# A change to a kernel

A Trainium2 kernel in raw Bass. Each change is traced through the code before it is run; then its result is given, and at the end why.

## The inputs

From the reference program:

~~~python
D_MODEL = 1024
BATCH = 1
SEQ = 256
DEPTH = 2
SSM_GROUPS = 32
SSM_GROUP_CH = 16
SSM_WIDTH = SSM_GROUPS * SSM_GROUP_CH
SSM_STATE = 64
DT_MIN = 0.001
DT_MAX = 0.1
N_HEADS = 8
HEAD_DIM = 64
ATTN_WIDTH = N_HEADS * HEAD_DIM
MOBA_BLOCK = 256
MOBA_TOPK = 3
Q_BLOCK = 128
ROPE_THETA = 10000.0
D_IN = SSM_WIDTH + 3 * ATTN_WIDTH + 2 * D_MODEL
N_GROUPS = 4
EXPERTS_PER_GROUP = 8
N_EXPERTS = N_GROUPS * EXPERTS_PER_GROUP
EXPERT_TOPK = 2
D_EXPERT = 512
EXPERT_ROWS = 256
NORM_EPS = 1e-6
kernel_name = "hybrid_s5_moba_hmoe_trunk"
~~~

The reference program's inputs, by name, type and shape:

~~~text
x: float32 [1, 256, 1024]
norm1_g: float32 [2, 1024]
w_in: float32 [2, 1024, 4096]
ssm_a_re: float32 [2, 32, 64]
ssm_a_im: float32 [2, 32, 64]
ssm_log_dt: float32 [2, 32]
ssm_b_re: float32 [2, 32, 64, 16]
ssm_b_im: float32 [2, 32, 64, 16]
ssm_c_re: float32 [2, 32, 16, 64]
ssm_c_im: float32 [2, 32, 16, 64]
ssm_d: float32 [2, 512]
w_glu: float32 [2, 512, 2048]
q_norm_g: float32 [2, 64]
k_norm_g: float32 [2, 64]
w_attn: float32 [2, 512, 1024]
w_out: float32 [2, 1024, 1024]
norm2_g: float32 [2, 1024]
router_w_group: float32 [2, 1024, 4]
router_b_group: float32 [2, 4]
router_w_expert: float32 [2, 1024, 32]
router_b_expert: float32 [2, 32]
w_gate_up: float32 [2, 32, 1024, 1024]
w_down: float32 [2, 32, 512, 1024]
~~~

## The kernel

This version passes the check below. Parts that the changes do not touch are left out, as marked.

~~~python
import math
from contextlib import ExitStack
import numpy as np
import concourse.bass as bass
from concourse import mybir
F32 = mybir.dt.float32
I32 = mybir.dt.int32
U32 = mybir.dt.uint32
ALU = mybir.AluOpType
ACT = mybir.ActivationFunctionType
AX = mybir.AxisListType
P = 128
DEPTH = 2
D = 1024
SEQ = 256
NT = SEQ // P
# ... lines 17 to 19 left out
TILES = GROUPS * NSTATE // P
QUADS = TILES // 4
HALF = SEQ // 2
TW = HALF + 1
# ... lines 24 to 35 left out
EXTRA = SEQ // SLOTS
# ... lines 37 to 60 left out
def constants():
    c = np.zeros((P, N_CONST), np.float32)
    def put(name, value):
        a, b = CONST[name]
        c[:, a:b] = value
    row = np.arange(P)[:, None]
# ... lines 67 to 72 left out
    ang = np.arange(SEQ, dtype=np.float32)[:, None] * inv[None, :]
# ... lines 74 to 92 left out
class Counted:
    def __init__(self, start, per):
        self.start, self.per, self.n = start, per, 0
    def add(self):
        self.n += 1
    def value(self):
        return self.start + self.n
    def next(self):
        self.add()
        return self.value()
    def close(self):
        assert self.n == self.per, (self.n, self.per)
def trunk(nc, x, norm1_g, w_in, ssm_a_re, ssm_a_im, ssm_log_dt, ssm_b_re, ssm_b_im, ssm_c_re, ssm_c_im,
# ... lines 106 to 110 left out
    per, ahead = {}, {}
    def signal(name, times=1, start=0):
        sem = ctx.enter_context(nc.semaphore(name))
        per[sem.name], ahead[sem.name] = times, start
        return sem
    def at(sem, rnd, k):
        return rnd * per[sem.name] + k + ahead[sem.name]
    def counted(sem, rnd):
        return Counted(at(sem, rnd, 0), per[sem.name])
    ps = ctx.enter_context(nc.psum_tensor("ps", [P, 8, 512], F32))[:]
    xs = sb("xs", NT * D).rearrange("p (t d) -> p t d", t=NT)
    hT_all = sb("hT", KC * SEQ)
# ... lines 123 to 190 left out
    pre = a_(2048).rearrange("p (v i t) -> p v i t", v=4, i=4)
# ... lines 192 to 201 left out
    rms_inv = vtok_cols[:, 0:SEQ]
    exp_tmp = a_(128).rearrange("p (m n) -> p m n", m=4)
    one = a_(48).rearrange("p (m n) -> p m n", m=3)
# ... lines 205 to 219 left out
    b_lhs_cols = a_(2048)
    c_lhs_cols = a_(1536)
    cosT = a_(TILES * TW).rearrange("p (i t) -> p i t", i=TILES)
    sinT = a_(TILES * TW).rearrange("p (i t) -> p i t", i=TILES)
    edge = a_(32).rearrange("p (q r i) -> p q r i", q=QUADS, r=2)
    b_lhs = b_lhs_cols.rearrange("p (r o q s) -> p r o q s", r=2, o=2, q=QUADS)
    c_lhs = c_lhs_cols.rearrange("p (v q s) -> p v q s", v=3, q=QUADS)
    b_raw = b_lhs_cols[:, 0:512].rearrange("p (r i h) -> p r i h", r=2, i=TILES)
    c_raw = b_lhs_cols[:, 512:1024].rearrange("p (r q s) -> p r q s", r=2, q=QUADS)
    a_ = region(10 * SLOT + 3 * D)
    xT = xs.rearrange("p t (h c s) -> p t h c s", h=2, c=4)[:, :, 0]
    ybuf = xs.rearrange("p t (h n) -> p t h n", h=2)[:, :, 1]
    back = route_cols.rearrange("p (t s) -> p t s", t=NT)
    match = a_(256)
    pick = match
    backT = a_(256).rearrange("p (t s) -> p t s", t=NT)
    act_buf = rope_cols
    ffT = a_(512).rearrange("p (c s) -> p c s", c=4)
    x_rows = hT_all.rearrange("p (t k q) -> p t k q", t=NT, k=KC)
    x_cols = xs.rearrange("p t (q k) -> p t k q", k=KC)
    act_rows = ffT
    a_ = region(7 * SLOT)
    ov_sel = a_(OV_BLOCKS * NJ).rearrange("p (b j) -> p b j", b=OV_BLOCKS)
    ov_tmp = a_(OV_BLOCKS * NJ).rearrange("p (b j) -> p b j", b=OV_BLOCKS)
    ov_on, ov_cum, ov_v = a_(NJ), a_(NJ), a_(NJ)
    ov_at = a_(OV_BLOCKS)
    const_in, x_in = signal("const_in", 16), signal("x_in", 32)
    layer_in = signal("layer_in", 5 * 16)
    rows_in, setup_in, dt_in = signal("rows_in", 5 * 16), signal("setup_in", 6 * 16), signal("dt_in", 16)
    first_u = [signal(f"first_u{i}", 16) for i in range(2)]
    front_loads = [3, 3, 3, 2, 0, 0, 0, 0, 0, 1, 1]
    unit_loads = [UNITS // 2 + 3, UNITS + 2, UNITS + 1, UNITS, UNITS, UNITS - 1, UNITS - 1, UNITS - 1, UNITS - 2, UNITS // 2, 2]
    landed = [signal(f"landed{i}", 16 * (front_loads[i] + unit_loads[i])) for i in range(RING + 2)]
    tail_in = [signal(f"tail_in{n}", TRIO * 16) for n in range(7)]
    freed = signal("freed", 3)
    ov_landed = signal("ov_landed", 16 * 6 * OV_PAIRS)
    front_used = signal("front_used", FRONT_USES)
    unit_used = signal("unit_used", UNIT_STEPS, UNIT_STEPS)
    ov_used = signal("ov_used", 3 * OV_PAIRS, 1)
    stored = signal("stored", 64)
    act_order, std_ready, rstd_ready = signal("act_order"), signal("std_ready"), signal("rstd_ready", 2)
    x_turned, x_act, x_dve, router_ready = signal("x_turned", 4), signal("x_act", 3), signal("x_dve", 2), signal("router_ready")
    mid_std, mid_rstd = signal("mid_std", 2), signal("mid_rstd", 2)
    diag_ready, hT_mm, spread_mm, spread, hT_ready = signal("diag_ready", 2), signal("hT_mm", 4), signal("spread_mm"), signal("spread"), signal("hT_ready", 8)
    u_mm, uT_ready, k_mm = (signal(n) for n in ("u_mm", "uT_ready", "k_mm"))
    q_raw, k_raw, v_raw = (signal(n, 2) for n in ("q_raw", "k_raw", "v_raw"))
    rope_ready, qk_sq, qk_ss, qk_std = signal("rope_ready"), signal("qk_sq", 4), signal("qk_ss", 2), signal("qk_std", 2)
    qk_inv = signal("qk_inv", 2)
    q_roped, k_roped = signal("q_roped", 2), signal("k_roped", 2)
    qk_turned, qT_ready, kT_ready = signal("qk_turned", 2), signal("qT_ready", 2), signal("kT_ready", 2)
    scored, maxed, exped = signal("scored", 3), signal("maxed", 3), signal("exped", 16)
    p_turned, pT_ready, pv_done, o_ready = signal("p_turned", 3), signal("pT_ready", 6), signal("pv_done", 3), signal("o_ready", 3)
    o_turned, oT_ready = signal("o_turned"), signal("oT_ready", 2)
    bu_done, scanned, rotated, carried = signal("bu_done", 8), signal("scanned", 8), signal("rotated", 32), signal("carried", 4)
    saved, y_square = signal("saved", 4), signal("y_square", 16)
    y_done, y_ready, gelu_in, gelu_tanh, z_ready = (signal(n, 16 if n == "gelu_tanh" else 8) for n in ("y_done", "y_ready", "gelu_in", "gelu_tanh", "z_ready"))
    gate_mm, gate_out = signal("gate_mm", 6), signal("gate_out", 8)
    glu_mm, glu_tanh, glu_out = signal("glu_mm", 3), signal("glu_tanh", 4), signal("glu_out", 4)
    ya_mm, mixed = signal("ya_mm", 3), signal("mixed", 4)
    mixT_mm, mixT_act, mixT_dve = signal("mixT_mm", 4), signal("mixT_act", 2), signal("mixT_dve", 2)
    wo_done, x_mid, x_sum, x_new = signal("wo_done", 3), signal("x_mid", 4), signal("x_sum", 4), [signal(f"x_new{t}", 2) for t in range(NT)]
    vec_mm, vec_ready = signal("vec_mm"), signal("vec_ready")
    turn_ready, one_ready, turns_ready, tables_ready = signal("turn_ready"), signal("one_ready", 2), signal("turns_ready", 2), signal("tables_ready")
    sin_ready, half_ready = signal("sin_ready", 2), signal("half_ready", 2)
    f_ready, expanded = signal("f_ready"), signal("expanded", 4)
    bt_mm, ct_mm, b_ready, c_ready = signal("bt_mm"), signal("ct_mm"), signal("b_ready", 4), signal("c_ready", 3)
    logits_mm, group_max, group_exp, top_diff, top_exp = (signal(n, k) for n, k in (
        ("logits_mm", NT), ("group_max", 1), ("group_exp", 2), ("top_diff", 1), ("top_exp", 1)))
    assigned = signal("assigned", NT)
    pos_mm, routed, ov_listed = (signal(n) for n in ("pos_mm", "routed", "ov_listed"))
    spared = signal("spared", 2)
    x_rows_ready = signal("x_rows_ready", 2)
    dve_layer, dve_list = signal("dve_layer", 194), signal("dve_list", 25)
    settled = signal("settled")
    pool_layer = signal("pool_layer", 31)
    def pair_signals(prefix, pairs, gathers):
        s = {}
        s["match"] = signal(prefix + "match", gathers)
        for n in ("gathered", "xT"):
            s[n] = signal(prefix + n, 2 * gathers)
        for n in ("back", "tanh", "silu", "h", "ffT_mm", "backT_mm", "ffT", "backT", "y0_mm", "y0", "y1"):
            s[n] = signal(prefix + n, pairs)
        return s
    main, over = pair_signals("m_", UNITS, UNITS), pair_signals("ov_", OV_PAIRS, OV_PAIRS + 2)
    Y_BANK = (2, 2, 2, 2, 2, 2, 2, 7)
    GATE_BANK = (0, 1, 0, 1, 0, 3, 3, 3)
    GLU_BANK = (4, 6, 4, 6)
    WO_BANK = (4, 6)
    LOGIT_BANK = (4, 0)
    def wide(ap, axis, shape):
        return ap.unsqueeze(axis).to_broadcast([P] + list(shape))
    win_d = w_in.rearrange("l (k p) n -> l p k n", p=P)
    wattn_d = w_attn.rearrange("l (k p) n -> l p k n", p=P)
    wglu_d = w_glu.rearrange("l (k p) n -> l p k n", p=P)
    wout_d = w_out.rearrange("l (k p) n -> l p k n", p=P)
    wgu_d = w_gate_up.rearrange("l e (p k) n -> (l e) p k n", p=P)
    wdn_d = w_down.rearrange("l e (p k) n -> (l e) p k n", p=P)
    U0, V0, GS, GA = 0, D, 2 * D, 3 * D
    def flat(ap):
        return ap.rearrange("o p c n -> (o p) c n")
    def expert_part(index, i):
        if i >= 2 * TRIO:
            return flat(wdn_d[bass.ds(index, 1)])
        return flat(wgu_d[bass.ds(index, 1), :, 4 * (i // TRIO):4 * (i // TRIO) + 4, :])
    block = ctx.enter_context(nc.Block())
    @block.sync
    def _(sp):
        sp.dma_start(const("ident"), consts[:, 0:P]).then_inc(x_in, 16)
        sp.dma_start(xs, x.rearrange("o (t p) d -> p (o t) d", p=P)).then_inc(x_in, 16)
        for l in range(DEPTH):
            one_layer = bass.ds(l, 1)
            def load_rows(i, w, k, c):
                sp.dma_start(wide_slot(i), flat(w[one_layer, :, k:k + 4, c:c + D])).then_inc(landed[i], 16)
            def load_glu(i, k):
                sp.dma_start(slot_cols(i).rearrange("p (k n) -> p k n", k=2),
                             flat(wglu_d[one_layer, :, k:k + 2, :])).then_inc(landed[i], 16)
            def load_layer(dst, src):
                sp.dma_start(dst, src).then_inc(layer_in, 16)
            def load_expert(i, index):
                sp.dma_start(wide_slot(i), expert_part(index, i)).then_inc(landed[i], 16)
            def load_setup(dst, src):
                sp.dma_start(dst, src).then_inc(setup_in, 16)
            if l:
                sp.wait_ge(unit_used, at(unit_used, l, -2))
            if l:
                load_rows(0, win_d, 0, U0)
# ... lines 346 to 405 left out
            for n, (part, a, b) in enumerate(((0, 0, 1), (0, 1, 2), (0, 2, 4), (1, 0, 2), (1, 2, 4))):
                if n in (0, 1, 3):
                    sp.wait_ge(freed, at(freed, l, (1, 2, 0, 3)[n]))
                else:
                    sp.wait_ge(unit_used, at(unit_used, l, part + 1))
# ... lines 411 to 413 left out
                for e, index in ((1, duo + 1 if part else second + 1), (0, duo if part else second), (2, second + 2)):
                    load_piece(TRIO * part + e, index, a, 3 if n == 2 and e == 1 else b, landed[TRIO * part + e])
# ... lines 416 to 422 left out
            for part in (1, 2):
                sp.wait_ge(unit_used, at(unit_used, l, 4 + part))
                sp.sem_inc(settled, 1)
                for e in range(2):
                    load_expert(TRIO * part + e, second + e)
            def load_unit(u, home):
                first = l * EXPERTS + (u - 1) * TRIO
                sp.dma_start(wide_slot(home), expert_part(first, 0)).then_inc(landed[home], 16)
                for part in range(3):
                    sp.wait_ge(unit_used, at(unit_used, l, u * 3 + (part - 2)))
                    sp.sem_inc(settled, 1)
                    for e in range(TRIO):
                        if part or e:
                            load_expert(TRIO * part + e, first + e)
# ... lines 437 to 444 left out
            most = sp.value_load(ov_flag[0:1, 0:1], min_val=0, max_val=SEQ)
            with sp.If(most > 0):
# ... lines 447 to 451 left out
                with sp.Fori(0, OV_PAIRS) as i:
                    sp.wait_ge(ov_used, at(ov_used, l, i * 3))
                    for e in range(2):
                        expert = sp.value_load(ov_ids[0:1, bass.ds(i * 2 + e, 1)], min_val=0, max_val=EXPERTS - 1)
                        for part in range(3):
                            slot = TRIO * part + e
# ... lines 458 to 467 left out
            for part in (1, 2):
                sp.wait_ge(unit_used, at(unit_used, l, 3 * (UNITS - 2) + part + 1))
                sp.sem_inc(settled, 1)
                for n, (a, b) in enumerate(((0, 2), (2, 3), (3, 4))):
                    if part == 2 and n == 2:
                        break
                    for e in range(TRIO):
                        load_piece(TRIO * part + e, last + e, a, b, tail_in[3 * part - 3 + n])
            for half in range(2):
                c = slice(512 * half, 512 * half + 512)
# ... lines 478 to 480 left out
        for half in range(2):
            c = slice(512 * half, 512 * half + 512)
# ... lines 483 to 487 left out
    def _(pe):
        def norm(n):
            for k in range(KC):
# ... lines 491 to 495 left out
                for t in range(NT):
                    mm = pe.transpose(ps[:, k // 2, (k % 2) * SEQ + t * P:(k % 2) * SEQ + (t + 1) * P],
# ... lines 498 to 521 left out
            mm.then_inc(ct_mm, 1)
        pe.sem_inc(unit_used, ahead[unit_used.name])
        pe.sem_inc(ov_used, ahead[ov_used.name])
        pe.wait_ge(x_in, 32)
        norm(0)
        setup_vectors(0)
        for l in range(DEPTH):
            def weights(i, turn):
                pe.wait_ge(landed[i], at(landed[i], l, 16 * (turn + 1)))
            def project_u():
                for k in range(KC):
                    pe.wait_ge(hT_ready, at(hT_ready, l, k + 1))
                    if k % 4 == 0 and l:
                        weights(k // 4, 0)
                    elif k % 4 == 0:
                        pe.wait_ge(first_u[k // 4], 16)
                    for c in range(4):
                        mm = pe.matmul(ps[:, 4 + c // 2, (c % 2) * SEQ:(c % 2 + 1) * SEQ],
                                       wide_slot(k // 4)[:, k % 4, c * P:(c + 1) * P], hT[:, k],
                                       start=(k == 0 and c % 2 == 0), stop=(k == KC - 1), skip_group_check=True)
                mm.then_inc(u_mm, 1)
            def spread_rms():
                pe.wait_ge(diag_ready, at(diag_ready, l, 2))
                for t in range(NT):
                    mm = pe.matmul(ps[:, 6, t * P:(t + 1) * P], const("ones"), diag[:, t], start=True, stop=True)
                mm.then_inc(spread_mm, 1)
            def project_qk(which):
                if which == "q":
                    pe.wait_ge(hT_ready, at(hT_ready, l, KC))
                bank, slot, col = {"q": (0, 0, 512), "k": (2, 2, 0)}[which]
                for k in range(KC):
                    if k % 4 == 0:
                        weights(slot + k // 4, 0)
                    for t in range(NT):
                        mm = pe.matmul(ps[:, bank + t], hT[:, k, t * P:(t + 1) * P],
                                       wide_slot(slot + k // 4)[:, k % 4, col:col + 512], start=(k == 0), stop=(k == KC - 1))
                mm.then_inc(k_mm if which == "k" else front_used, 1)
            def project_v(t):
                if t == 0:
                    pe.wait_ge(uT_ready, at(uT_ready, l, 1))
                    pe.wait_ge(vec_ready, at(vec_ready, l, 1))
                for k in range(KC):
                    mm = pe.matmul(ps[:, 6 + t], hT[:, k, t * P:(t + 1) * P], wide_slot(2 + k // 4)[:, k % 4, 512:D],
                                   start=(k == 0), stop=(k == KC - 1))
                if t == NT - 1:
                    mm.then_inc(front_used, 1)
            def scan_input(k):
                half, q = divmod(k, 4)
                if k == 0:
                    pe.wait_ge(uT_ready, at(uT_ready, l, 1))
                if k == 0:
                    pe.wait_ge(b_ready, at(b_ready, l, 4))
                if k == 1:
                    pe.wait_ge(v_raw, at(v_raw, l, 2))
                if k >= 2:
# ... lines 577 to 583 stand in the diff
                mm.then_inc(bu_done, 1)
            def scan_output(k):
                q = k % 4
                if k == 0:
                    pe.wait_ge(c_ready, at(c_ready, l, 3))
                if 1 <= k < 7:
                    pe.wait_ge(y_ready, at(y_ready, l, k))
                pe.wait_ge(rotated, at(rotated, l, 4 * (k + 1)))
                for v in range(4):
                    for j in range(4):
                        mm = pe.matmul(ps[32 * j:32 * j + 32, Y_BANK[k], 0:P],
                                       c_lhs[:, (0, 1, 2, 2)[v], q, 32 * j:32 * j + 32], post[:, v, j],
                                       start=(v == 0), stop=(v == 3), skip_group_check=True)
                mm.then_inc(y_done, 1)
            def turn_heads(w):
                if w == 0:
                    pe.wait_ge(q_roped, at(q_roped, l, 2))
                    pe.wait_ge(gate_out, at(gate_out, l, 5))
                else:
                    pe.wait_ge(k_roped, at(k_roped, l, 2))
                    pe.wait_ge(qT_ready, at(qT_ready, l, 2))
                for t in range(NT):
                    for c in range(4):
                        mm = pe.transpose(ps[:, c // 2, (c % 2) * SEQ + t * P:(c % 2) * SEQ + (t + 1) * P],
                                          raw[:, 2 * w + t, c * P:(c + 1) * P], const("ident"))
                mm.then_inc(qk_turned, 1)
            BATCH = [(0, range(0, 8)), (1, range(0, 4)), (1, range(4, 8))]
            def bank(b):
                return (0, 2, 0)[b]
            def scores(b):
                tile, heads = BATCH[b]
                n = P * (tile + 1)
                if b == 0:
                    pe.wait_ge(gate_out, at(gate_out, l, 5))
                    pe.wait_ge(qT_ready, at(qT_ready, l, 2))
                    pe.wait_ge(kT_ready, at(kT_ready, l, 2))
                if b == 1:
                    pe.wait_ge(y_ready, at(y_ready, l, 7))
                    pe.wait_ge(gate_out, at(gate_out, l, 8))
                if b == 2:
                    pe.wait_ge(o_ready, at(o_ready, l, 1))
                for i, h in enumerate(heads):
                    r = slice(64 * (h % 2), 64 * (h % 2) + 64)
                    mm = pe.matmul(ps[:, bank(b) + h % 2, (i // 2) * n:(i // 2 + 1) * n],
                                   qT[r, h // 2, tile * P:(tile + 1) * P], kT[r, h // 2, 0:n], start=True, stop=True)
                mm.then_inc(scored, 1)
            def turn_probs(b):
                pe.wait_ge(exped, at(exped, l, (8, 12, 16)[b]))
                for j in range(8):
                    mm = pe.transpose(ps[:, bank(b) + j // 4, (j % 4) * P:(j % 4 + 1) * P], probs[:, j * P:(j + 1) * P],
# ... lines 634 to 637 left out
                pe.wait_ge(pT_ready, at(pT_ready, l, 2 * (b + 1)))
                for i, h in enumerate(heads):
                    s = (h % 2) * (len(heads) // 2) + i // 2
                    for c in range(tile + 1):
                        j = s * (tile + 1) + c
                        mm = pe.matmul(ps[:, bank(b), i * HD:(i + 1) * HD], probs[:, j * P:(j + 1) * P],
                                       vtok[:, c, h * HD:(h + 1) * HD], start=(c == 0), stop=(c == tile))
                mm.then_inc(pv_done, 1)
            def turn_attention():
                pe.wait_ge(o_ready, at(o_ready, l, 3))
                for t in range(NT):
                    for c in range(4):
                        mm = pe.transpose(ps[:, 2 + c // 2, (c % 2) * SEQ + t * P:(c % 2) * SEQ + (t + 1) * P],
                                          attn[:, t, c * P:(c + 1) * P], const("ident"))
                mm.then_inc(o_turned, 1)
            def gate(j, ks=range(KC)):
                of_attention, u = divmod(j, 4)
                t, half = divmod(u, 2)
                slot = 2 * of_attention
                if u == 0:
                    weights(slot, 1)
                    weights(slot + 1, 1)
                if 0 in ks:
                    if j < 2:
                        pe.wait_ge(b_ready, at(b_ready, l, 4))
                    elif j < 5:
                        pe.wait_ge(gate_out, at(gate_out, l, j - 1))
                    elif j == 5:
                        pe.wait_ge(c_ready, at(c_ready, l, 3))
                    else:
                        pe.wait_ge(gate_out, at(gate_out, l, j))
                for k in ks:
                    mm = pe.matmul(ps[:, GATE_BANK[j]], hT[:, k, t * P:(t + 1) * P],
                                   wide_slot(slot + k // 4)[:, k % 4, 512 * half:512 * half + 512],
                                   start=(k == 0), stop=(k == KC - 1))
                if KC - 1 in ks:
                    mm.then_inc(front_used if u == 3 else gate_mm, 1)
            def attention_project(u):
                t, half = divmod(u, 2)
                if u == 0:
                    pe.wait_ge(oT_ready, at(oT_ready, l, 2))
                    weights(2, 2)
                if u >= 2:
                    pe.wait_ge(mixed, at(mixed, l, u - 1))
                for c in range(4):
                    mm = pe.matmul(ps[:, u % 2], oT[:, c, t * P:(t + 1) * P],
                                   wide_slot(2)[:, c, 512 * half:512 * half + 512], start=(c == 0), stop=(c == 3))
                mm.then_inc(front_used if u == 3 else ya_mm, 1)
            def ssm_project(u, ks=range(4)):
                t, half = divmod(u, 2)
                if 0 in ks:
                    pe.wait_ge(z_ready, at(z_ready, l, 4 * (t + 1)))
                    if u == 0:
                        pe.wait_ge(scanned, at(scanned, l, 7))
                        weights(0, 2)
                        weights(1, 2)
                    elif u == 1:
                        pe.wait_ge(y_ready, at(y_ready, l, 8))
                    else:
                        pe.wait_ge(glu_out, at(glu_out, l, u - 1))
                for k in ks:
                    for w in range(2):
                        mm = pe.matmul(ps[:, GLU_BANK[u] + w], uT[:, k, t * P:(t + 1) * P],
                                       slot_cols(k // 2).rearrange("p (k c n) -> p k c n", k=2, c=2)[:, k % 2, w, 512 * half:512 * half + 512],
                                       start=(k == 0), stop=(k == 3))
                if 3 in ks:
                    mm.then_inc(front_used if u == 3 else glu_mm, 1)
            def turn_mix(t):
                pe.wait_ge(mixed, at(mixed, l, 2 * (t + 1)))
                if t:
                    pe.wait_ge(mixT_act, at(mixT_act, l, t))
                    pe.wait_ge(mixT_dve, at(mixT_dve, l, t))
                for c in range(KC):
                    mm = pe.transpose(ps[:, 2 + c // 4, (c % 4) * P:(c % 4 + 1) * P], mix[:, t, c * P:(c + 1) * P],
                                      const("ident"))
                    if c % 4 == 3:
                        mm.then_inc(mixT_mm, 1)
            def project_out(t, half, ks=range(KC)):
                if half == 0 and 0 in ks:
                    pe.wait_ge(mixT_act, at(mixT_act, l, t + 1))
                    pe.wait_ge(mixT_dve, at(mixT_dve, l, t + 1))
                    pe.wait_ge(glu_out, at(glu_out, l, 3 + t))
                for k in ks:
                    if t == 0 and half == 0 and k % 4 == 0:
                        weights(9 + k // 4, 0)
                    mm = pe.matmul(ps[:, WO_BANK[t] + half], hT[:, k, t * P:(t + 1) * P],
                                   wide_slot(9 + k // 4)[:, k % 4, 512 * half:512 * half + 512], start=(k == 0), stop=(k == KC - 1))
                if KC - 1 in ks:
                    mm.then_inc(front_used if t and half else wo_done, 1)
            def turn_x(t, half):
                pe.wait_ge(x_mid, at(x_mid, l, 2 * t + half + 1))
                for c in range(4 * half, 4 * half + 4):
                    bank = 1 if t and c >= 6 else 2 * t + half
                    mm = pe.transpose(ps[:, bank, (c % 4) * P:(c % 4 + 1) * P], xs[:, t, c * P:(c + 1) * P], const("ident"))
                mm.then_inc(x_turned, 1)
            def route(t, half):
                if t == 0 and half == 0:
                    pe.wait_ge(router_ready, at(router_ready, l, 1))
                if (t, half) != (0, 1):
                    pe.wait_ge(x_act, at(x_act, l, 2 * t + half - t + 1))
                if half:
                    pe.wait_ge(x_dve, at(x_dve, l, t + 1))
                for k in range(4 * half, 4 * half + 4):
                    mm = pe.matmul(ps[:, LOGIT_BANK[t], 0:36], hT[:, k, t * P:(t + 1) * P], router_w[:, k],
                                   start=(k == 0), stop=(k == KC - 1))
                if half:
# ... lines 744 to 847 left out
            def unit(i, experts, lane_cols, first=False, last=False, turn=0, odd=False):
                def arrived(part):
                    for e in range(experts):
                        slot = TRIO * part + e
# ... lines 852 to 857 left out
                        else:
                            pieces = 0 if first else (2, 1, 0)[part] - (e == 2)
# ... lines 860 to 862 left out
                for h in range(2):
# ... lines 864 to 868 left out
                    for k in range(4 * h, 4 * h + 4):
# ... lines 870 to 873 left out
                        for half in range(2):
                            for n in range(4):
                                r = slice(LANE * n, LANE * (n + 1))
# ... lines 877 to 886 left out
                def down(c, half):
                    for n in range(4):
                        r = slice(LANE * n, LANE * (n + 1))
# ... lines 890 to 910 left out
            def pair(S, i):
                pe.wait_ge(S["xT"], at(S["xT"], l, 2 * i + 2))
                for k in range(KC):
                    for half in range(2):
                        for e in range(2):
                            rows_e = slice(SLOTS * e, SLOTS * (e + 1))
# ... lines 917 to 924 left out
                for half in range(2):
                    for c in range(4):
                        for e in range(2):
                            rows_e = slice(SLOTS * e, SLOTS * (e + 1))
# ... lines 929 to 959 left out
            most = pe.value_load(ov_flag[0:1, 0:1], min_val=0, max_val=SEQ)
# ... lines 961 to 977 left out
    def _(act):
# ... lines 979 to 988 left out
        def norm_squares(n):
# ... lines 990 to 992 left out
            act.wait_ge(act_order, A.value())
# ... lines 994 to 999 left out
        def setup_sines(n, h):
# ... lines 1001 to 1004 left out
            act.activation(sinT[:, 8 * h:8 * h + 8], turn_a[:, h], ACT.Sin, scale=TWO_PI).then_inc(sin_ready, 1)
# ... lines 1006 to 1009 left out
        for l in range(DEPTH):
# ... lines 1011 to 1030 left out
            def save(k):
                act.wait_ge(scanned, at(scanned, l, k + 1))
                act.copy(edge[:, k], wst[:, :, :, HALF - 1]).then_inc(saved, 1)
# ... lines 1034 to 1124 left out
            def x_square(t, half):
                c = slice(512 * half, 512 * half + 512)
# ... lines 1127 to 1171 left out
            most = act.value_load(ov_flag[0:1, 0:1], min_val=0, max_val=SEQ)
# ... lines 1173 to 1188 left out
    def _(ve):
# ... lines 1190 to 1196 left out
        def norm_turned(n, gain):
            for k in range(KC):
                if k % 2 == 0:
                    ve.wait_ge(hT_mm, at(hT_mm, n, k // 2 + 1))
                ve.tensor_scalar(hT[:, k], ps[:, k // 2, (k % 2) * SEQ:(k % 2 + 1) * SEQ], gain[:, k:k + 1], None,
                                 ALU.mult).then_inc(hT_ready, 1)
        def angles(S, h):
            a, b = turn_a[:, h], turn_b[:, h]
            tiles = slice(8 * h, 8 * h + 8)
            step = wide(const("step"), 1, [8, TW])
            ve.tensor_tensor(a, step, wide(turns_hi[:, tiles], 2, [8, TW]), ALU.mult).then_inc(dve_layer, 1)
# ... lines 1208 to 1212 left out
            ve.tensor_tensor(b, step, wide(turns_lo[:, tiles], 2, [8, TW]), ALU.mult).then_inc(dve_layer, 1)
# ... lines 1214 to 1219 left out
        def exp(S, out, x, n):
# ... lines 1221 to 1227 left out
            for part in (LN2_HIGH, LN2_LOW):
                ve.scalar_tensor_tensor(r, k, -part, r, ALU.mult, ALU.add).then_inc(dve_layer, 1)
# ... lines 1230 to 1292 left out
            ve.wait_ge(dve_layer, S.next())
            ve.tensor_tensor(f_re, f_re, den, ALU.mult).then_inc(dve_layer, 1)
            ve.wait_ge(dve_layer, S.next())
            ve.tensor_tensor(f_im, a_bar_im, a_re, ALU.mult).then_inc(dve_layer, 1)
            ve.wait_ge(dve_layer, S.next())
            ve.tensor_tensor(sc1, sc0, a_im, ALU.mult).then_inc(dve_layer, 1)
            ve.wait_ge(dve_layer, S.next())
            ve.tensor_tensor(f_im, f_im, sc1, ALU.subtract).then_inc(dve_layer, 1)
            ve.wait_ge(dve_layer, S.next())
            ve.tensor_tensor(f_im, f_im, den, ALU.mult).then_inc(f_ready, 1)
        def setup_second(n, S):
            for h in range(2):
                ve.wait_ge(half_ready, at(half_ready, n, h + 1))
                b = turn_b[:, h]
                ins = ve.tensor_scalar(cosT[:, 8 * h:8 * h + 8], b, -2.0, 1.0, ALU.mult, ALU.add)
                if h == 0:
                    ins.then_inc(dve_layer, 1)
                    ve.wait_ge(dve_layer, S.next())
                else:
                    ins.then_inc(tables_ready, 1)
                    ve.wait_ge(sin_ready, at(sin_ready, n, 2))
                    ve.wait_ge(tables_ready, at(tables_ready, n, 1))
        take_vectors(0)
        norm_turned(0, turned("norm1"))
        ve.wait_ge(const_in, 16)
        norm_scale(0)
        for l in range(DEPTH):
            L = counted(dve_layer, l)
            for ap, value in ((glog[:, :, 0:8 - EGROUPS], -BIG), (ov_slot, -1.0), (ov_weight, 0.0), (chosen[:, TRIO * (UNITS - 1):], 1.0)):
                ve.memset(ap, value).then_inc(dve_layer, 1)
                ve.wait_ge(dve_layer, L.next())
            setup_first(l, L)
            ve.wait_ge(spread_mm, at(spread_mm, l, 1))
            ve.tensor_copy(rms_inv, ps[:, 6, 0:SEQ]).then_inc(spread, 1)
            ve.wait_ge(spread, at(spread, l, 1))
            ve.wait_ge(u_mm, at(u_mm, l, 1))
            ve.tensor_tensor(uT, ps[:, 4:6].rearrange("p b (q s) -> p (b q) s", q=2), wide(rms_inv, 1, [QUADS, SEQ]),
                             ALU.mult).then_inc(uT_ready, 1)
            angles(L, 0)
            angles(L, 1)
            setup_second(l, L)
            def head_rms(w):
                ve.wait_ge(qk_sq, at(qk_sq, l, 2 * w + 2))
                ve.tensor_reduce(head_ss[:, 2 * w:2 * w + 2], squares.rearrange("p t (h d) -> p t h d", h=HEADS), AX.X,
                                 ALU.add).then_inc(qk_ss, 1)
                ve.wait_ge(qk_std, at(qk_std, l, w + 1))
                ve.reciprocal(head_ss[:, 2 * w:2 * w + 2], head_rs[:, 2 * w:2 * w + 2]).then_inc(qk_inv, 1)
            head_rms(0)
            head_rms(1)
            def scan(k):
                half, q = divmod(k, 4)
                tiles = slice(4 * q, 4 * q + 4)
                b = 4 + 2 * (k % 2)
                ve.wait_ge(bu_done, at(bu_done, l, k + 1))
                cs, sn = (x[:, tiles, 0:HALF].rearrange("p (b j) t -> p b j t", b=2) for x in (cosT, sinT))
                re, im = (ps[:, b:b + 2, r * SEQ:(r + 1) * SEQ].rearrange("p b (j t) -> p b j t", j=2) for r in range(2))
                out4 = [pre[:, v].rearrange("p (b j) t -> p b j t", b=2) for v in range(4)]
                if k > 0:
                    ve.wait_ge(scanned, at(scanned, l, k))
                for o, x, table in ((0, re, cs), (1, im, sn), (2, im, cs), (3, re, sn)):
                    ve.tensor_tensor(out4[o], x, table, ALU.mult).then_inc(dve_layer, 1)
                    L.add()
                ve.wait_ge(dve_layer, L.value() - 2)
                ve.tensor_tensor(pre[:, 0], pre[:, 0], pre[:, 1], ALU.add).then_inc(dve_layer, 1)
                ve.wait_ge(dve_layer, L.next() - 1)
                ve.tensor_tensor(pre[:, 2], pre[:, 2], pre[:, 3], ALU.subtract).then_inc(dve_layer, 1)
                ve.wait_ge(dve_layer, L.next())
                if k > 0:
                    ve.wait_ge(rotated, at(rotated, l, 4 * k))
                if 0 < k <= 4:
                    ve.wait_ge(saved, at(saved, l, k))
                if half:
                    ve.wait_ge(carried, at(carried, l, q + 1))
                for j in range(4):
                    for r in range(2):
                        first = 0.0 if half == 0 else carry[:, r, 4 * q + j:4 * q + j + 1]
                        ins = ve.tensor_tensor_scan(wst[:, r, j], decay[:, 4 * q + j:4 * q + j + 1].to_broadcast([P, HALF]),
                                                    pre[:, 2 * r, j], first, ALU.mult, ALU.add)
                ins.then_inc(scanned, 1)
            def skip(k):
                half, q = divmod(k, 4)
                ve.wait_ge(y_done, at(y_done, l, k + 1))
                if k > 0:
                    ve.wait_ge(z_ready, at(z_ready, l, k))
                ve.scalar_tensor_tensor(y1, uT[:, q, half * HALF:(half + 1) * HALF], turned("skip")[:, q:q + 1],
                                        ps[:, Y_BANK[k], 0:P], ALU.mult, ALU.add).then_inc(y_ready, 1)
            def softmax_in(b):
                ve.wait_ge(scored, at(scored, l, b + 1))
                if b > 0:
                    ve.wait_ge(pv_done, at(pv_done, l, b))
                bank = (0, 2, 0)[b]
                flat_ps = ps[:, bank:bank + 2].rearrange("p b n -> p (b n)")
                if b == 0:
                    v, w = (z.rearrange("p (s k) -> p s k", s=8) for z in (probs, flat_ps))
                    ve.tensor_tensor(v, w, wide(const("causal"), 1, [8, P]), ALU.add).then_inc(dve_layer, 1)
                    ve.wait_ge(dve_layer, L.next())
                    ve.tensor_reduce(row_max, v, AX.X, ALU.max).then_inc(dve_layer, 1)
                    ve.wait_ge(dve_layer, L.next())
                    n = 8
                else:
                    v, w = (z.rearrange("p (s c k) -> p s c k", s=4, c=2) for z in (probs, flat_ps))
                    ve.tensor_copy(v[:, :, 0], w[:, :, 0]).then_inc(dve_layer, 1)
                    ve.wait_ge(dve_layer, L.next())
                    ve.tensor_tensor(v[:, :, 1], w[:, :, 1], wide(const("causal"), 1, [4, P]), ALU.add).then_inc(dve_layer, 1)
                    ve.wait_ge(dve_layer, L.next())
                    ve.tensor_reduce(row_max[:, 0:4], probs.rearrange("p (s k) -> p s k", s=4), AX.X, ALU.max).then_inc(dve_layer, 1)
                    ve.wait_ge(dve_layer, L.next())
                    n = 4
                ve.tensor_scalar(row_max[:, 0:n], row_max[:, 0:n], -ATT_SCALE, None, ALU.mult).then_inc(maxed, 1)
            def attention_out(b):
                ve.wait_ge(pv_done, at(pv_done, l, b + 1))
                n = (8, 4, 4)[b]
                ve.reciprocal(row_inv[:, 0:n], row_sum[:, 0:n]).then_inc(dve_layer, 1)
                ve.wait_ge(dve_layer, L.next())
                dst = attn[:, (0, 1, 1)[b], (0, 0, 256)[b]:(512, 256, 512)[b]].rearrange("p (h d) -> p h d", h=n)
                ve.tensor_tensor(dst, ps[:, (0, 2, 0)[b], 0:n * HD].rearrange("p (h d) -> p h d", h=n),
                                 wide(row_inv[:, 0:n], 2, [n, HD]), ALU.mult).then_inc(o_ready, 1)
# ... lines 1410 to 1448 left out
            def residual(t, half):
# ... lines 1450 to 1453 left out
                c = slice(512 * half, 512 * half + 512)
# ... lines 1455 to 1560 left out
            trios = slice(0, TRIO * (UNITS - 1))
            duo = slice(TRIO * (UNITS - 1), EXPERTS)
# ... lines 1563 to 1570 left out
            ve.wait_ge(dve_layer, L.value())
# ... lines 1572 to 1663 left out
            most = ve.value_load(ov_flag[0:1, 0:1], min_val=0, max_val=SEQ)
            with ve.If(most > 0):
                Q = counted(dve_list, l)
                def by_round(z):
                    return z.rearrange("p (r e) -> p r e", r=EXTRA)
                ve.tensor_tensor(by_round(ov_on), wide(left, 1, [EXTRA, EXPERTS]), wide(const("ov_limit"), 2, [EXTRA, EXPERTS]), ALU.is_gt).then_inc(dve_list, 1)
                ve.wait_ge(dve_list, Q.next())
                ve.tensor_tensor_scan(ov_cum, const("ones")[:, 0:NJ], ov_on, 0.0, ALU.mult, ALU.add).then_inc(dve_list, 1)
                ve.wait_ge(dve_list, Q.next())
                ve.tensor_tensor(ov_sel, wide(ov_cum, 1, [OV_BLOCKS, NJ]), wide(const("ov_block"), 2, [OV_BLOCKS, NJ]), ALU.is_equal).then_inc(dve_list, 1)
                ve.wait_ge(dve_list, Q.next())
                ve.tensor_tensor(ov_sel, ov_sel, wide(ov_on, 1, [OV_BLOCKS, NJ]), ALU.mult).then_inc(dve_list, 1)
                ve.wait_ge(dve_list, Q.next())
                ve.tensor_tensor(ov_tmp.rearrange("p b (r e) -> p (b r) e", e=EXPERTS), ov_sel.rearrange("p b (r e) -> p (b r) e", e=EXPERTS),
                                 wide(const("expert"), 1, [OV_BLOCKS * EXTRA, EXPERTS]), ALU.mult).then_inc(dve_list, 1)
                ve.wait_ge(dve_list, Q.next())
                ve.tensor_reduce(ov_at, ov_tmp, AX.X, ALU.add).then_inc(dve_list, 1)
                ve.wait_ge(dve_list, Q.next())
                ve.tensor_copy(ov_ids, ov_at).then_inc(ov_listed, 1)
                served, beyond = trio_tmp[:, 0:EXPERTS], trio_tmp[:, EXPERTS:2 * EXPERTS]
                ve.tensor_scalar(served, chosen, float(LANE), float(LANE), ALU.mult, ALU.add).then_inc(dve_list, 1)
                ve.wait_ge(dve_list, Q.next())
                for t in range(NT):
                    ve.tensor_tensor(beyond, slot_of[:, t], served, ALU.subtract).then_inc(dve_list, 1)
                    ve.wait_ge(dve_list, Q.next())
                    ve.tensor_tensor(by_round(ov_v), wide(beyond, 1, [EXTRA, EXPERTS]), wide(const("ov_limit"), 2, [EXTRA, EXPERTS]),
                                     ALU.subtract).then_inc(dve_list, 1)
                    ve.wait_ge(dve_list, Q.next())
                    ve.tensor_tensor(ov_tmp, ov_sel, wide(ov_v, 1, [OV_BLOCKS, NJ]), ALU.mult).then_inc(dve_list, 1)
                    ve.wait_ge(dve_list, Q.next())
                    ve.tensor_reduce(ov_slot[:, t, 0:OV_BLOCKS], ov_tmp, AX.X, ALU.add).then_inc(dve_list, 1)
                    ve.wait_ge(dve_list, Q.next())
                    for r in range(EXTRA):
                        e = slice(r * EXPERTS, (r + 1) * EXPERTS)
                        ve.tensor_tensor(ov_tmp[:, :, e], ov_sel[:, :, e], wide(weight_of[:, t], 1, [OV_BLOCKS, EXPERTS]), ALU.mult).then_inc(dve_list, 1)
                        ve.wait_ge(dve_list, Q.next())
                    ve.tensor_reduce(ov_weight[:, t, 0:OV_BLOCKS], ov_tmp, AX.X, ALU.add).then_inc(dve_list, 1)
                    ve.wait_ge(dve_list, Q.next())
# ... lines 1702 to 1718 left out
            with ve.Else():
                for s in [dve_list, ov_listed] + [over[n] for n in ("match", "xT", "back", "silu", "h", "backT", "y1")]:
# ... lines 1721 to 1737 left out
    def _(pool):
# ... lines 1739 to 1761 left out
        for l in range(DEPTH):
# ... lines 1763 to 1779 left out
            def rotate(k):
                half, q = divmod(k, 4)
                tiles = slice(4 * q, 4 * q + 4)
                pool.wait_ge(scanned, at(scanned, l, k + 1))
                if k > 0:
                    pool.wait_ge(y_done, at(y_done, l, k))
                for v, (table, r) in enumerate(((cosT, 0), (sinT, 1), (sinT, 0), (cosT, 1))):
                    pool.tensor_tensor(post[:, v], wst[:, r], table[:, tiles, 0:HALF], ALU.mult).then_inc(rotated, 1)
                if half == 0:
                    cs, sn = (wide(table[:, tiles, HALF], 1, [2, 4]) for table in (cosT, sinT))
                    c = carry[:, :, tiles]
                    pool.wait_ge(saved, at(saved, l, k + 1))
                    pool.tensor_tensor(c[:, 0:2], edge[:, q], cs, ALU.mult).then_inc(pool_layer, 1)
                    pool.tensor_tensor(c[:, 2:4], edge[:, q], sn, ALU.mult).then_inc(pool_layer, 1)
# ... lines 1794 to 1798 left out
            def gelu(k):
# ... lines 1800 to 1803 left out
                pool.tensor_tensor(uT[:, q, half * HALF:(half + 1) * HALF], y2, y1, ALU.mult).then_inc(z_ready, 1)
# ... lines 1805 to 1836 left out
def kernel(**inputs):
# ... lines 1838 to 1850 left out
    args.append(nc.dram_tensor("out_dram", (1, SEQ, D), _mybir.dt.float32, kind="ExternalOutput").ap())
# ... lines 1852 to 1854 left out
~~~

## The check

Each version is built for the chip and then run in the instruction-level simulator with its race detector on. The run must end, and the outputs must be finite and agree with the reference within bounds. A version can fail by a data race, a semaphore race, a deadlock, NaN or inf, wrong values, a read of memory that it has not written, or a refusal by the build. The simulator fills memory that was never written with NaN and refuses most reads of bytes that still belong to an earlier tile. The race detector takes semaphore waits and drains, with what follows from them, as order. Queue order serves between TensorE's matmuls and transposes, except in the row-tile case below; on another engine it does not order a compute instruction's write after an earlier compute instruction's read, whatever the distance. It also counts as data races, when nothing orders them, two engines on one PSUM bank and 32-partition quadrant, reads included; two matmuls from different row tiles of one tiling mode into one bank and quadrant; and two Pool instructions in which different Q7 cores both read or both write the same 16 partitions, the cores being counted from each operand's start partition. A wait on an engine's compute instruction covers its earlier compute instructions. Most reads of SBUF or PSUM bytes last written under another tensor's name are refused, padding included.

## Change 1, to the kernel above

~~~diff
--- before.py
+++ after.py
@@ -577,7 +577,7 @@
                     pe.wait_ge(scanned, at(scanned, l, k - 1))
                 for part in range(2):
                     for j in (0, 2, 1, 3):
-                        r = slice(64 * (j // 2), 64 * (j // 2) + 64)
+                        r = slice(32 * j, 32 * j + 32)
                         mm = pe.matmul(ps[:, 4 + 2 * (k % 2) + j // 2, (2 * part + j % 2) * P:(2 * part + j % 2 + 1) * P],
                                        b_lhs[r, part, j % 2, q], uT[r, q, half * HALF:(half + 1) * HALF],
                                        start=True, stop=True)
~~~

### Trace

1. The diff has one hunk, in `scan_input(k)` on TensorE. The partition slice `r` changes from `slice(64 * (j // 2), 64 * (j // 2) + 64)` to `slice(32 * j, 32 * j + 32)`. It is applied to both operands, `b_lhs[r, part, j % 2, q]` (stationary) and `uT[r, q, half * HALF:(half + 1) * HALF]` (moving). The output `ps[:, 4 + 2 * (k % 2) + j // 2, ...]`, the order `(0, 2, 1, 3)`, the flags and `bu_done` are untouched.

2. Shapes. `b_lhs` is `b_lhs_cols` of 2048 columns viewed as `p r o q s` with r=2, o=2, q=QUADS. From 32 groups × 64 states / 128, TILES = 16 and QUADS = 4, so s = 2048 / 16 = 128. Each matmul is now K=32, M=128, N=HALF=128. Both operands start on the same partition, 0, 32, 64 or 96. The Trainium skill, "TensorE: Matmul & The Clock Gate", states that the row tile position comes from the operands' start partition, at one of 0/32/64/96. By that rule the new operands are legal.

3. Old loop at k=0 (banks 4 and 5), part=0:
   - j=0: rows 0-63, bank 4, columns 0-127
   - j=2: rows 64-127, bank 5, columns 0-127
   - j=1: rows 0-63, bank 4, columns 128-255
   - j=3: rows 64-127, bank 5, columns 128-255

   Part 1 repeats this at columns 256-511. Bank 4 received only row tile 0-63 and bank 5 only row tile 64-127. Each bank had a single row tile, so queue order served.

4. New loop at k=0, part=0:
   - j=0: rows 0-31, bank 4, columns 0-127
   - j=2: rows 64-95, bank 5, columns 0-127
   - j=1: rows 32-63, bank 4, columns 128-255
   - j=3: rows 96-127, bank 5, columns 128-255

   Part 1 starts with j=0, rows 0-31, bank 4, columns 256-383. Bank 4 is now written alternately from row tiles 0 and 32, and bank 5 from row tiles 64 and 96. All outputs are `ps[:, ...]`, 128 partitions, so all four quadrants of each bank are shared. At k=1 and k=7 the same pattern falls on banks 6 and 7, and at k=4 on banks 4 and 5 again.

5. Do the values change? State tile 4q+j holds 128 states, that is 2 groups of 64, fed by 2 × 16 = 32 channels. In `uT[:, q]` those channels are partitions 32j to 32j+31. The old K=64 product was right only if `b_lhs[r, part, j % 2, q]` held zeros on the other 32 rows of the half, which explains the `o` axis. For j=1, o=1, the live rows are then 32-63; for j=2, o=0, rows 64-95; for j=3, o=1, rows 96-127. The new slice picks those rows. `scan_output` pairs tile j with output partitions `32 * j:32 * j + 32` of the same channel layout, in agreement. The lines that fill `b_lhs` are left out. On the printed layout the sums lose only zero terms.

6. Are new bytes read? Rows 32j to 32j+31 lie inside 64·(j//2) to 64·(j//2)+63 for each j, with the same columns. Every read is a subset of an old read, covered by `pe.wait_ge(uT_ready, ...)` and `pe.wait_ge(b_ready, at(b_ready, l, 4))` at k=0. No unwritten memory is touched.

7. Does anything order j=0 and j=1 on bank 4? Between them stands only the matmul j=2 into bank 5. The waits of `scan_input` (`uT_ready`, `b_ready`, `v_raw`, `scanned`) all precede `for part in range(2)`. The only increment, `mm.then_inc(bu_done, 1)`, sits on the eighth matmul. No wait or drain lies inside the loop. The Trainium skill, "PSUM — Partial Sum Buffer", states that different row tiles may not access one bank at the same time, that software must synchronise them, and that two such writes into one bank and quadrant raise the collision, disjoint columns being no protection for bank collisions. The check gives queue order no weight between two matmuls from different row tiles of one tiling mode into one bank and quadrant. Both matmuls are in the same 32-row mode, with different row tiles, the same bank and the same quadrants: an unordered pair, at the third matmul of k=0, layer 0.

8. Remaining places. Each matmul has `start=True, stop=True`, so nothing accumulates and the written-bits play no part. `bu_done` still counts one per k, 8 per layer, matching `signal("bu_done", 8)`. The reader `scan(k)` waits `bu_done` at k+1, on the last matmul; the overwrite at k ≥ 2 waits `scanned` at k−1. These cross-engine orders stand as before, and no deadlock arises.

9. Weighing. The operands meet the tile-position rule, the reads are subsets of old ones, and the values are probably unchanged, so the change reads as a real optimisation. The riskiest access is the j=1 write into bank 4 from rows 32-63 after the j=0 write from rows 0-31, and no line closes it. It occurs on every schedule, in the first `scan_input` call, before any output could be compared. A build refusal is possible but has no support in the printed lines. The forecast is a data race, a PSUM bank conflict between row tiles.

Verdict before the run: it fails with a data race (chance of passing: 4 in 100).

### Result

The version failed with a data race.

~~~text
PsumBankConflict: PSUM bank conflict (core 0): PE WRITE(ps) and the earlier PE WRITE(ps) both use PSUM bank 4, partitions 0-31, and nothing orders them: the earlier instruction is PE instruction #116 and engine PE is only synchronized with PE instructions through #91. PSUM collision: two Tensor Engine matmuls from different row tiles (stationary operands at SBUF partitions 0 and 32, tiling mode 32x128) write the same PSUM bank quadrant (partitions 0-127 and 0-127) without ordering. The PE array runs different row tiles of one tiling mode concurrently; on trn2 this is NRT error 1004 (PSUM_COLLISION) at 4 or more fp32 columns per matmul and silently wrong sums at 1-2 columns.
Prior Instruction I-975 :  PE Matmult wait:S[b_ready]>=4 out=[dt.float32@ps_set+2048:[[4096, 128], [1, 128]]] in=[dt.float32@pool_all_set+28672:[[45056, 32], [1, 128]], dt.float32@pool_all_set+36864:[[45056, 32], [1, 128]]] start_tensor_calc=True stop_tensor_calc=True tile_size=(32, 128) tile_position=(0, 0) 
Current Instruction I-977 :  PE Matmult out=[dt.float32@ps_set+2176:[[4096, 128], [1, 128]]] in=[dt.float32@pool_all_set+1470464:[[45056, 32], [1, 128]], dt.float32@pool_all_set+1479168:[[45056, 32], [1, 128]]] start_tensor_calc=True stop_tensor_calc=True tile_size=(32, 128) tile_position=(32, 0) 
~~~

## Trying a fix

Steps 4 and 7 found this fault: I-975 is j=0, row tile 0, and I-977 is j=1, row tile 32, both in bank 4 at k=0. A repair can complete j=0 and j=2 before j=1 and j=3 start. Two banks per k cannot separate four row tiles.

~~~diff
--- before.py
+++ after.py
@@ -272,4 +272,5 @@
     o_turned, oT_ready = signal("o_turned"), signal("oT_ready", 2)
     bu_done, scanned, rotated, carried = signal("bu_done", 8), signal("scanned", 8), signal("rotated", 32), signal("carried", 4)
+    bu_even = signal("bu_even", 8)
     saved, y_square = signal("saved", 4), signal("y_square", 16)
     y_done, y_ready, gelu_in, gelu_tanh, z_ready = (signal(n, 16 if n == "gelu_tanh" else 8) for n in ("y_done", "y_ready", "gelu_in", "gelu_tanh", "z_ready"))
@@ -576,10 +577,14 @@
                 if k >= 2:
                     pe.wait_ge(scanned, at(scanned, l, k - 1))
-                for part in range(2):
-                    for j in (0, 2, 1, 3):
+                for odd in range(2):
+                    if odd:
+                        pe.wait_ge(bu_even, at(bu_even, l, k + 1))
+                    for part, j in ((0, odd), (0, odd + 2), (1, odd), (1, odd + 2)):
                         r = slice(32 * j, 32 * j + 32)
                         mm = pe.matmul(ps[:, 4 + 2 * (k % 2) + j // 2, (2 * part + j % 2) * P:(2 * part + j % 2 + 1) * P],
                                        b_lhs[r, part, j % 2, q], uT[r, q, half * HALF:(half + 1) * HALF],
                                        start=True, stop=True)
+                    if not odd:
+                        mm.then_inc(bu_even, 1)
                 mm.then_inc(bu_done, 1)
             def scan_output(k):
~~~

Each bank now receives one row tile in the first four matmuls and the other in the last four, with a wait on the fourth between them. Reuse at k+2 stays behind bu_done and scanned. The new semaphore counts one per k, eight per layer, and its increment precedes its wait, so no deadlock follows. Remaining risks are a semaphore limit in left-out lines, or weights outside the chosen 32 rows in the left-out fill of b_lhs; both look small. Chance of passing: 90 in 100.

The patched version passed the check.

The run confirms the cause and the order that `bu_even` supplies, in the simulator; the patched version was not run on a chip. The patch cures the fault and keeps all 32-row slices. It gives up overlap between the even and the odd row tiles of one k, and makes j=1 wait for j=2 as well, though they use different banks. The pass also shows that the forecast's two doubts, the semaphore limit and the fill of `b_lhs`, did no harm here.

## Why change 1 failed

The rule is in the message and in the Trainium skill, "PSUM — Partial Sum Buffer": different row tiles may not access one bank at once, and software must order them. The passing kernel had the same output line, protected by `64 * (j // 2)`, which gave each bank one row tile.

A chip would be harmed too: at 128 fp32 columns per matmul, message and skill page both give error 1004.

The trace in hindsight. Step 7 decided it, with the rows that step 4 lists, and it holds. The result settles the doubt in step 9 about a build refusal: the matmuls built with `tile_size=(32, 128)`. Step 5 rested on the left-out lines that fill `b_lhs`. The patched version keeps the 32-row slice and the same `b_lhs` index and passed in the simulator, which supports the zero-rows reading. The trace named no second fault, and the run of the patched version showed none.

To carry over. When a change narrows the partition slice of matmul operands to 32 or 64 rows, list for each PSUM bank which row tiles now write it. Two row tiles of one tiling mode on one bank and quadrant need separate banks or quadrants, or a wait or an explicit drain between them, even at disjoint columns.
